# Four-layer transformer forward pass with attention, latent and pooling mixers

A Trainium2 kernel in raw Bass, and a series of changes to it. Each change is traced through the code, then its result is given.

The kernel keeps the residual stream of 256 tokens by 1024 channels in `xT` and runs four layers over it, each a mixer followed by a gated FFN. `SP` streams weight units through three `raw` buffers; `AC` and `DV` split each into a high and a low part held in rings of five, and `PE` forms every split product from three matmuls into PSUM banks. Python code first appends closures to one queue per engine, and `play` emits them inside the block at the end. `do` returns a token of semaphore and count, `wait` turns tokens into `wait_ge`, and these tokens are what orders the engines. The running sums of squares for the norms of `xT` are kept in `ssum`, and in `ssum2` for the pooling mixer's second norm.

## The inputs

The reference program's inputs, by name, type and shape:

~~~text
x: float32 [1, 256, 1024]
norm_mix: float32 [2, 1024]
norm_ffn: float32 [2, 1024]
norm_final: float32 [1024]
a_w_qkv: float32 [1, 1024, 3072]
a_w_o: float32 [1, 1024, 1024]
b_w_in: float32 [1, 1024, 672]
b_q_norm: float32 [1, 384]
b_w_uq: float32 [1, 384, 1536]
b_kv_norm: float32 [1, 256]
b_w_ukv: float32 [1, 256, 2048]
b_w_o: float32 [1, 1024, 1024]
c_w_qkv: float32 [0, 1024, 9216]
c_w_o: float32 [0, 1024, 1024]
d_w_qkv: float32 [0, 1024, 3072]
d_w_o: float32 [0, 1024, 1024]
ffn_w_gate: float32 [2, 1024, 2816]
ffn_conv_w: float32 [2, 3, 2816]
ffn_conv_b: float32 [2, 2816]
ffn_w_up: float32 [2, 1024, 2816]
ffn_w_down: float32 [2, 2816, 1024]
mix_norm_2: float32 [2, 1024]
ffn_norm_2: float32 [2, 1024]
pool_w_2: float32 [1, 4, 256, 256]
pool_b_2: float32 [1, 1024]
pool_scale_2: float32 [1, 1024]
attn_wqkv_2: float32 [1, 1024, 3072]
attn_q_norm_2: float32 [1, 64]
attn_k_norm_2: float32 [1, 64]
attn_rel_bias_2: float32 [1, 16, 513]
attn_wo_2: float32 [1, 1024, 1024]
ffn_w_gate_2: float32 [2, 1024, 2816]
ffn_w_val_2: float32 [2, 1024, 2816]
ffn_conv_w_2: float32 [2, 3, 2816]
ffn_conv_b_2: float32 [2, 2816]
ffn_w_out_2: float32 [2, 2816, 1024]
~~~

## The kernel

This version passes the check below. Parts that the changes do not touch are left out, as marked.

~~~python
from contextlib import ExitStack
import numpy as np
import concourse.bass as bass
from concourse import mybir
F32 = mybir.dt.float32
F32R = mybir.dt.float32r
I32 = mybir.dt.int32
ALU = mybir.AluOpType
ACT = mybir.ActivationFunctionType
AX_X = mybir.AxisListType.X
S, D, KD = 256, 1024, 8
NF = 22
NG = 4
UNIT = 2048
RAW, RING = 3, 5
LOOK = 2
EPS = 1e-6
MAGIC = 1597463007.0
VECS = [("norm_mix", 16), ("norm_ffn", 16), ("norm_final", 8), ("mix_norm_2", 16), ("ffn_norm_2", 16),
        ("pool_b", 8), ("pool_scale", 8), ("b_q_norm", 3), ("b_kv_norm", 2), ("q_norm", 1), ("k_norm", 1),
        ("conv_w", 4 * 3 * NF), ("conv_b", 4 * NF)]
VEC_AT, VEC_N = {}, 0
for _name, _n in VECS:
    VEC_AT[_name] = VEC_N
    VEC_N += _n
CONSTS = [("ident", 128), ("cos0", 128), ("sin0", 128), ("cos1", 64), ("sin1", 64), ("mask0", 384),
          ("mask3", 384)]
CON_AT, CON_N = {}, 0
for _name, _n in CONSTS:
    CON_AT[_name] = CON_N
    CON_N += _n
def unit_plan():
    plan = []
    def qkv(name):
        unit = lambda part, g: plan.append((name, part * 4 + g, KD, 256))
        unit(1, 0)
        unit(0, 0)
        for g in range(4):
            if g < 3:
                unit(1, g + 1)
                unit(0, g + 1)
            unit(2, g)
    def out(name):
        for m in range(4):
            plan.append((name, m, KD, 256))
    def ffn(layer):
        for i in range(11):
            plan.append((f"gate{layer}", i, KD, 256))
            plan.append((f"up{layer}", i, KD, 256))
        for m in range(4):
            for c, nk in enumerate((8, 8, 6)):
                plan.append((f"down{layer}_{c}", m, nk, 256))
    qkv("a_qkv")
    out("a_o")
    ffn(0)
    plan.append(("b_in", 0, KD, 256))
    plan.append(("b_in", 1, KD, 256))
    plan.append(("b_in2", 0, KD, 160))
    for g in range(4):
        plan.append(("b_uq", g, 3, 384))
        plan.append(("b_ukv", g, 2, 512))
    out("b_o")
    ffn(1)
    plan.append(("pool", 0, KD, 256))
    ffn(2)
    qkv("d_qkv")
    out("d_o")
    ffn(3)
    return plan
class Engine:
    def __init__(self, name, sem):
        self.name, self.sem, self.n, self.queue, self.seen = name, sem, 0, [], {}
    def wait(self, *tokens):
        for t in tokens:
            if t is None:
                continue
            sem, value = t
            if self.seen.get(id(sem), 0) < value:
                self.seen[id(sem)] = value
                self.queue.append(lambda e, sem=sem, value=value: e.wait_ge(sem, value))
    def do(self, fn, *tokens):
        self.wait(*tokens)
        self.n += 1
        self.queue.append(lambda e: fn(e).then_inc(self.sem, 1))
        return (self.sem, self.n)
    def quiet(self, fn, *tokens):
        self.wait(*tokens)
        self.queue.append(fn)
    def now(self):
        return (self.sem, self.n)
    def play(self, e):
        for fn in self.queue:
            fn(e)
def build(nc, dram, out):
    plan = unit_plan()
    with ExitStack() as ctx:
        def sb(name, shape, dt=F32, stack=ctx):
            return stack.enter_context(nc.sbuf_tensor(name, shape, dt))
        def sem(name):
            return ctx.enter_context(nc.semaphore(name))
        PE = Engine("pe", sem("s_pe"))
        AC = Engine("act", sem("s_act"))
        DV = Engine("dve", sem("s_dve"))
        PO = Engine("pool", sem("s_pool"))
        SP = Engine("sp", sem("s_sp"))
# ... lines 106 to 110 left out
        wlo = [sb(f"wlo{i}", [128, UNIT], F32R) for i in range(RING)]
        xT = sb("xT", [128, KD, S])
        xh = sb("xh", [128, KD, S], F32R)
        xl = sb("xl", [128, KD, S], F32R)
        con = sb("con", [128, CON_N])
        vec = sb("vec", [128, VEC_N])
# ... lines 117 to 160 left out
        bank = [ctx.enter_context(nc.psum_tensor(f"bank{i}", [128, 512], F32)) for i in range(4)]
        SB = ctx.enter_context(nc.psum_tensor("SB", [128, 2, 512], F32))
        TB = ctx.enter_context(nc.psum_tensor("TB", [128, 2, 512], F32))
        def cst(name):
            n = dict(CONSTS)[name]
            return con[:, CON_AT[name]:CON_AT[name] + n]
        def vcol(name, i):
            return vec[:, VEC_AT[name] + i:VEC_AT[name] + i + 1]
        ident = cst("ident")
        t_x, t_x2, t_vec, t_con = (s_x, 16), (s_x2, 16), (s_vec, 16), (s_con, 16)
        SP.quiet(lambda e: e.dma_start(vec[:, :], dram["vec"]).then_inc(s_vec, 16))
        SP.quiet(lambda e: e.dma_start(xT[:, 0:4, :], dram["x"][:, 0:4, :]).then_inc(s_x, 16))
        t_ones = DV.do(lambda e: e.memset(ones[:, :], 1.0))
        hi_t, lo_t, used = {}, {}, {}
        stream = {"dma": 0, "hi": 0, "lo": 0}
        def load_unit():
            n = stream["dma"]
            if n >= len(plan):
                return
            name, i, nk, w = plan[n]
            SP.wait(lo_t.get(n - RAW))
            SP.quiet(lambda e: e.dma_start(raw[n % RAW][:, 0:nk * w], dram[name][i]).then_inc(s_raw[n % RAW], 16))
            stream["dma"] += 1
        def raw_here(n):
            return (s_raw[n % RAW], 16 * (n // RAW + 1))
        def split_hi():
            n = stream["hi"]
            if n >= len(plan) or (n >= RING and n - RING not in used):
                return False
            _, _, nk, w = plan[n]
            hi_t[n] = AC.do(lambda e: e.activation(whi[n % RING][:, 0:nk * w], raw[n % RAW][:, 0:nk * w], ACT.Copy),
                            raw_here(n), used.get(n - RING))
            stream["hi"] += 1
            return True
        def split_lo():
            n = stream["lo"]
            if n >= stream["hi"]:
                return
            _, _, nk, w = plan[n]
            lo_t[n] = DV.do(lambda e: e.tensor_tensor(wlo[n % RING][:, 0:nk * w], raw[n % RAW][:, 0:nk * w],
                                                      whi[n % RING][:, 0:nk * w].bitcast(F32), ALU.subtract),
                            hi_t[n], raw_here(n), used.get(n - RING))
            stream["lo"] += 1
            load_unit()
        def ahead(n):
            if lazy["on"]:
                ready(n)
                lazy["n"] = n
                return
            while stream["hi"] < n + LOOK + 2 and split_hi():
                if stream["hi"] > 1:
                    split_lo()
            while stream["lo"] < min(stream["hi"], n + LOOK + 1):
                split_lo()
        lazy = {"on": False, "n": 0}
        def catch_up():
            if stream["hi"] < lazy["n"] + LOOK + 2:
                split_hi()
            if stream["lo"] < min(stream["hi"], lazy["n"] + LOOK + 1):
                split_lo()
        def ready(n):
            while stream["lo"] <= n:
                if stream["hi"] <= stream["lo"]:
                    assert split_hi()
                split_lo()
        def unit(n):
            _, _, nk, w = plan[n]
            r = n % RING
            return (whi[r][:, 0:nk * w].rearrange("p (k n) -> p k n", k=nk),
                    wlo[r][:, 0:nk * w].rearrange("p (k n) -> p k n", k=nk))
        at = {"unit": 0}
        def next_unit():
            at["unit"] += 1
            return at["unit"] - 1
        free = [[] for _ in range(4)]
        turn = {"n": 0}
        held = set()
        def take():
            while True:
                b = turn["n"] % 4
                turn["n"] += 1
                if b not in held:
                    return b
        def hold():
            b = take()
            held.add(b)
            return b
        def three(po, ah, al, bh, bl, start, stop, tokens=(), done=False):
            PE.quiet(lambda e: e.matmul(po, ah, bh, start=start, stop=False, skip_group_check=True), *tokens)
            PE.quiet(lambda e: e.matmul(po, ah, bl, start=False, stop=False, skip_group_check=True))
            last = lambda e: e.matmul(po, al, bh, start=False, stop=stop, skip_group_check=True)
            if done:
                return PE.do(last)
            PE.quiet(last)
        def tensorT(n, b, k0, k1, ch_t, act_h, act_l, first, last, kk=0, mt=2):
            wh, wl = unit(n)
            po = bank[b][:, :].rearrange("p (m s) -> p m s", m=2)
            tok = None
            for k in range(k0, k1):
                for m in range(mt):
                    end = last and k == k1 - 1
                    waits = [hi_t[n], lo_t[n], *ch_t(k + kk)] + (free[b] if first and k == k0 and m == 0 else [])
                    tok = three(po[:, m, :], wh[:, k, m * 128:(m + 1) * 128], wl[:, k, m * 128:(m + 1) * 128],
                                act_h[:, k + kk, :], act_l[:, k + kk, :],
                                start=(first and k == k0 and m == 0), stop=end,
                                tokens=waits, done=(k == k1 - 1 and m == mt - 1))
            return tok
        x_t = [None] * KD
        xs_t = [[None, None] for _ in range(KD)]
        def split_x(k, gain, gi):
            g = vcol(gain, gi) if isinstance(gain, str) else gain[:, gi:gi + 1]
            a = AC.do(lambda e: e.activation(xh[:, k, :], xT[:, k, :], ACT.Copy, scale=g), x_t[k], t_vec, PE.now())
            d = DV.do(lambda e: e.scalar_tensor_tensor(out=xl[:, k, :], in0=xT[:, k, :], scalar=g,
                                                       in1=xh[:, k, :].bitcast(F32), op0=ALU.mult,
                                                       op1=ALU.subtract), a)
            xs_t[k] = [a, d]
        ss_t = {"t": None}
        sq_free = {"t": None}
        def squares(c):
            if c == 0:
                ss_t["t"] = AC.do(lambda e: e.activation(ssum[:, :, :], xT[:, 0:2, :], ACT.Square),
                                  x_t[0], x_t[1], PE.now())
                return
            a = AC.do(lambda e: e.activation(sq[:, :, :], xT[:, 2 * c:2 * c + 2, :], ACT.Square),
                      x_t[2 * c], x_t[2 * c + 1], sq_free["t"])
            ss_t["t"] = sq_free["t"] = DV.do(
                lambda e: e.tensor_tensor(ssum[:, :, :], ssum[:, :, :], sq[:, :, :], ALU.add), a, ss_t["t"])
        ss2 = {"t": None, "sq": None}
        def scaled_squares(c):
            dst = ssum2 if c == 0 else sq2
            for m in range(2):
                a = AC.do(lambda e, m=m: e.activation(dst[:, m, :], xT[:, 2 * c + m, :], ACT.Square,
                                                      scale=vcol("norm_final", 2 * c + m)), x_t[2 * c + m],
                          ss2["sq"], t_vec)
            ss2["t"] = a if c == 0 else DV.do(lambda e: e.tensor_tensor(ssum2[:, :, :], ssum2[:, :, :], sq2[:, :, :],
                                                                        ALU.add), a, ss2["t"])
            ss2["sq"] = ss2["t"] if c else None
        def rsqrt(v, y, t, tok):
            tok = DV.do(lambda e: e.tensor_scalar(t.bitcast(I32), v.bitcast(I32), 1, None,
                                                  ALU.logical_shift_right), tok)
            tok = DV.do(lambda e: e.tensor_scalar(y.bitcast(I32), t.bitcast(I32), -1.0, MAGIC, ALU.mult,
                                                  ALU.add), tok)
            for _ in range(3):
                tok = DV.do(lambda e: e.scalar_tensor_tensor(out=t, in0=y, scalar=-0.5, in1=v, op0=ALU.mult,
                                                             op1=ALU.mult), tok)
                tok = DV.do(lambda e: e.tensor_tensor(t, t, y, ALU.mult), tok)
                tok = DV.do(lambda e: e.scalar_tensor_tensor(out=y, in0=t, scalar=1.5, in1=y, op0=ALU.add,
                                                             op1=ALU.mult), tok)
            return tok
        s_free, tb_free = {"t": []}, {"t": []}
        rcol, rv, rt = small[:, 0, 0:2], small[:, 1, 0:2], small[:, 2, 0:2]
        r_t = {"col": None, "row": None}
        def token_sums(src, dst, tok):
            for h in range(2):
                for c in range(2):
                    fn = lambda e, h=h, c=c: e.matmul(dst[:, h:h + 1], src[:, c, h * 128:(h + 1) * 128],
                                                      ones[:, 0:1], start=(h == 0 and c == 0), stop=(c == 1),
                                                      skip_group_check=True)
                    if h == 1 and c == 1:
                        return PE.do(fn)
                    PE.quiet(fn, tok, t_ones, *s_free["t"])
        def rms_col():
            m = token_sums(ssum, SB[:, 0, :], ss_t["t"])
            v = DV.do(lambda e: e.tensor_scalar(rv, SB[:, 0, 0:2], 1.0 / D, EPS, ALU.mult, ALU.add), m, AC.now(),
                      PE.now())
            s_free["t"] = [v]
            r_t["col"] = rsqrt(rv, rcol, rt, v)
        def rms_row(col=None, row=None, q=0):
            col = rcol if col is None else col
            row = rb if row is None else row
            for h in range(2):
                t = DV.do(lambda e, h=h: e.tensor_scalar(dg[:, h, :], ident, col[:, h:h + 1], None, ALU.mult),
                          r_t["col"], t_con, PE.now())
            PE.quiet(lambda e: e.matmul(TB[:, q, 0:128], ones[:, :], dg[:, 0, :], start=True, stop=True,
                                        skip_group_check=True), t, *tb_free["t"])
            m = PE.do(lambda e: e.matmul(TB[:, q, 128:256], ones[:, :], dg[:, 1, :], start=True, stop=True,
                                         skip_group_check=True))
            r_t["row"] = DV.do(lambda e: e.tensor_copy(row[:, :], TB[:, q, 0:256]), m)
            tb_free["t"] = [r_t["row"]]
        def residual(b, c, tok, gain=None, gi=0, sums=True):
            r = DV.do(lambda e: e.tensor_tensor(xT[:, 2 * c:2 * c + 2, :].rearrange("p k s -> p (k s)"),
                                                bank[b][:, :], xT[:, 2 * c:2 * c + 2, :].rearrange("p k s -> p (k s)"),
                                                ALU.add), tok, *xs_t[2 * c], *xs_t[2 * c + 1], AC.now())
            free[b] = [r]
            x_t[2 * c] = x_t[2 * c + 1] = r
            if sums:
                squares(c)
            if sums == 2:
                scaled_squares(c)
            if gain is not None:
                for k in (2 * c, 2 * c + 1):
                    split_x(k, gain, gi + k)
        def ffn(layer, func, next_gain, next_gi, sums=True):
            cw = lambda tap, f: vcol("conv_w", (layer * 3 + tap) * NF + f)
            cb = lambda f: vcol("conv_b", layer * NF + f)
            late = []
            xw = lambda k: xs_t[k]
            for i in range(2):
                pads = DV.do(lambda e, i=i: e.memset(gp[i][:, :, 0:2], 0.0), PE.now(), AC.now())
            conv = [None, None]
            hs_t = [[None, None] for _ in range(NF)]
            def evacuate(i, bg, bu, tg, tu, top):
# ... lines 363 to 368 left out
                free[bg] = [d0]
                rest = late.pop(0)() if late else None
                a0 = AC.do(lambda e: e.activation(ct[:, 0, :], g[:, 0, 0:S], ACT.Identity, scale=cw(0, 2 * i),
                                                  bias=cb(2 * i)), d0)
# ... lines 373 to 380 left out
                if rest:
                    rest[1]()
                d1 = DV.do(lambda e: e.tensor_tensor(ub[:, :, :], pu, rbb, ALU.mult), tu)
                free[bu] = [d1]
                for tap in (1, 2):
                    for m, a in ((0, a0), (1, a1)):
                        conv[m] = DV.do(lambda e, tap=tap, m=m: e.scalar_tensor_tensor(
                            out=ct[:, m, :], in0=g[:, m, tap:S + tap], scalar=cw(tap, 2 * i + m), in1=ct[:, m, :],
                            op0=ALU.mult, op1=ALU.add), a, conv[m])
                conv_read[i] = conv[1]
                if stream["hi"] <= top:
# ... lines 392 to 394 left out
                a2 = AC.do(lambda e: e.activation(ct[:, :, :], ct[:, :, :], func), *conv)
                while stream["hi"] <= top and split_hi():
                    if stream["lo"] < stream["hi"] - 1:
                        split_lo()
                def finish():
                    d3 = DV.do(lambda e: e.tensor_tensor(hb[:, :, :], ct[:, :, :], ub[:, :, :], ALU.mult), a2, d1,
                               hs_t[2 * i - 1][0])
                    tk = {}
                    def high():
                        tk["a"] = AC.do(lambda e: e.activation(hh[:, 2 * i:2 * i + 2, :], hb[:, :, :], ACT.Copy), d3)
                    def low():
                        d4 = DV.do(lambda e: e.tensor_tensor(hl[:, 2 * i:2 * i + 2, :], hb[:, :, :],
                                                             hh[:, 2 * i:2 * i + 2, :].bitcast(F32), ALU.subtract),
                                   tk["a"])
                        hs_t[2 * i] = hs_t[2 * i + 1] = [tk["a"], d4]
                    return high, low
                late.append(finish)
            conv_read = {}
            for i in range(11):
                n0, n1_ = next_unit(), next_unit()
                ready(n1_)
                bg, bu = take(), take()
                if i == 0:
                    ready(n1_ + 2)
                    for k in range(KD):
                        tg = tensorT(n0, bg, k, k + 1, xw, xh, xl, k == 0, k == KD - 1)
                        tu = tensorT(n1_, bu, k, k + 1, xw, xh, xl, k == 0, k == KD - 1)
                        if k == KD - 1:
                            rms_col()
                    used[n0] = used[n1_] = tu
                    first = (i, bg, bu, tg, tu, n0 + 6)
                    continue
                else:
                    tg = used[n0] = tensorT(n0, bg, 0, KD, xw, xh, xl, True, True)
                    if i == 1:
                        rms_row()
                        evacuate(*first)
                    tu = used[n1_] = tensorT(n1_, bu, 0, KD, xw, xh, xl, True, True)
                evacuate(i, bg, bu, tg, tu, n0 + 6)
            for fn in late.pop(0)():
                fn()
            for c in range(4):
                b = take()
                k0 = 0
                for j, nk in enumerate((8, 8, 6)):
                    n = next_unit()
                    ahead(n)
                    t = used[n] = tensorT(n, b, 0, nk, lambda k: hs_t[k], hh, hl, j == 0, j == 2, kk=k0)
                    k0 += nk
                residual(b, c, t, next_gain, next_gi, sums)
        def natural(n, banks, act_h, act_l, act_t, halves=None):
            wh, wl = unit(n)
            _, _, nk, w = plan[n]
            toks = []
            for h in (range(2) if halves is None else halves):
                b = banks[h % len(banks)]
                po = bank[b][:, 0:w] if len(banks) == 2 else bank[b][:, h * 256:h * 256 + w]
                new = len(banks) == 2 or h == 0
                for k in range(nk):
                    waits = [hi_t[n], lo_t[n], *act_t(k)] + (free[b] if k == 0 and new else [])
                    sl = slice(h * 128, (h + 1) * 128)
                    tok = three(po, act_h[:, k, sl], act_l[:, k, sl], wh[:, k, :], wl[:, k, :],
                                start=(k == 0), stop=(k == nk - 1), tokens=waits, done=(k == nk - 1))
                toks.append(tok)
            return toks
        def stat(i, j):
            return small[:, 3 + i, 4 * (j % 3):4 * (j % 3) + 4]
        sc_free = [[], [], []]
        pt_t, o_t = {}, {}
        pt_free = {"t": []}
        p_t = {}
        v_t = {}
        def scores(j, heads, scale, mask, m_t):
            sc, mxs, nms, lsum = scs[j % 3], stat(0, j), stat(1, j), stat(2, j)
            for a, (q, k, toks) in enumerate(heads):
                PE.quiet(lambda e, a=a, q=q, k=k: e.matmul(SB[:, a, 0:128], q[:, 0:128], k[:, 0:128], start=True,
                                                           stop=True, skip_group_check=True), *toks, *s_free["t"])
                m = PE.do(lambda e, a=a, q=q, k=k: e.matmul(SB[:, a, 128:384], q[:, 128:256], k[:, 0:256],
                                                            start=True, stop=True, skip_group_check=True))
            d = DV.do(lambda e: e.scalar_tensor_tensor(out=sc[:, :, :], in0=SB[:, :, 0:384], scalar=scale, in1=mask,
                                                       op0=ALU.mult, op1=ALU.add), m, *m_t, *sc_free[j % 3])
            s_free["t"] = [d]
            d1 = DV.do(lambda e: e.tensor_reduce(mxs[:, 0:2], sc[:, :, 0:128], AX_X, ALU.max), d)
# ... lines 478 to 485 left out
        def normalize(j):
            sc, lsum, linv = scs[j % 3], stat(2, j), stat(3, j)
            d = DV.do(lambda e: e.reciprocal(linv, lsum), p_t[j])
            for a in range(2):
                for h, sl in ((0, slice(0, 128)), (1, slice(128, 384))):
                    x = DV.do(lambda e, a=a, h=h, sl=sl: e.tensor_scalar(
                        sc[:, a, sl], sc[:, a, sl], linv[:, 2 * h + a:2 * h + a + 1], None, ALU.mult), d)
            p_t[j] = x
        def transposes(j):
            sc = scs[j % 3]
            for a in range(2):
                for c in range(3):
                    m = PE.do(lambda e, a=a, c=c: e.transpose(TB[:, a, c * 128:(c + 1) * 128],
                                                              sc[:, a, c * 128:(c + 1) * 128], ident),
                              p_t[j], *tb_free["t"])
            sc_free[j % 3] = [m]
            x = AC.do(lambda e: e.activation(pt[:, :, :], TB[:, :, 0:384], ACT.Copy), m, *pt_free["t"])
            tb_free["t"] = [x]
            pt_t[j] = x
        def values(j):
            b = take()
            for a in range(2):
                o = slice(64 * a, 64 * a + 64)
                col = slice((2 * j + a) * 64, (2 * j + a) * 64 + 64)
                PE.quiet(lambda e, a=a, o=o, col=col: e.matmul(bank[b][o, 0:128], vv[:, 0, col], pt[:, a, 0:128],
                                                               start=True, stop=True, skip_group_check=True),
                         pt_t[j], *v_t[j // 2], *free[b])
                PE.quiet(lambda e, a=a, o=o, col=col: e.matmul(bank[b][o, 128:256], vv[:, 0, col], pt[:, a, 128:256],
                                                               start=True, stop=False, skip_group_check=True))
                m = PE.do(lambda e, a=a, o=o, col=col: e.matmul(bank[b][o, 128:256], vv[:, 1, col],
                                                                pt[:, a, 256:384], start=False, stop=True,
                                                                skip_group_check=True))
            pt_free["t"] = [m]
# ... lines 519 to 522 left out
            o_t[j] = [a_, d_]
        def project_out(gain, gi, sums=True):
            n0, n1_ = next_unit(), next_unit()
            bb = [None, None]
            st = {}
            ow = lambda k: o_t[k]
            def piece(ks):
                def run():
                    for k in ks:
                        if k == 0:
                            ahead(n0)
                            ahead(n1_)
                            st["b"] = (hold(), hold())
                        b0, b1 = st["b"]
                        st["t0"] = tensorT(n0, b0, k, k + 1, ow, oh, ol, k == 0, k == KD - 1)
                        st["t1"] = tensorT(n1_, b1, k, k + 1, ow, oh, ol, k == 0, k == KD - 1)
                return run
            def finish():
                used[n0] = used[n1_] = st["t1"]
                held.clear()
                ready(n0 + 5)
                for c in (2, 3):
                    n = next_unit()
                    b = take()
                    t = used[n] = tensorT(n, b, 0, KD, ow, oh, ol, True, True)
                    if c == 2:
                        residual(st["b"][0], 0, st["t1"], gain, gi, sums)
                        residual(st["b"][1], 1, st["t1"], gain, gi, sums)
                    residual(b, c, t, gain, gi, sums)
            return (lambda ks: piece(ks)()), finish
        def heads_mixer(kind, gain, gi):
            last = {}
            rc = {}
            def begin():
                rms_col()
                if kind == 0:
                    for h in range(2):
                        for nm, c in (("cos0", 0), ("sin0", 1)):
                            rc["t"] = DV.do(lambda e, h=h, nm=nm, c=c: e.tensor_scalar(
                                crs[:, c, h, :], cst(nm)[:, h * 64:(h + 1) * 64], rcol[:, h:h + 1], None, ALU.mult),
                                r_t["col"], t_con)
# ... lines 564 to 668 left out
            def pair_heads(j):
                g, c = j // 2, j % 2
                tk = [tt_t[g, 0], tt_t[g, 1]]
                return [(qT[g % 2][64 * a:64 * a + 64, c, :], kT[g % 2][64 * a:64 * a + 64, c, :], tk)
                        for a in range(2)]
            def mask_of(j):
                if kind == 0:
                    return cst("mask0").unsqueeze(1).to_broadcast([128, 2, 384]), [t_con]
                g, c = j // 2, j % 2
                return bm[g % 2][:, 2 * c:2 * c + 2, :], [bm_t[g]]
# ... lines 679 to 682 left out
            def slots_of(g):
                v = groups[g][0]
                if g == 3:
                    return [[v(2, 0)], [v(2, 1)], []]
                half, turn_over = groups[g + 1] = group(g + 1)
                return [[half(1, 0)], [half(1, 1)], [half(0, 0)], [half(0, 1), turn_over(1)], [v(2, 0)],
                        [turn_over(0), v(2, 1)]]
            sc_free[0] = sc_free[1] = sc_free[2] = [PE.now()]
            weave(slots_of, pair_heads, 0.125, mask_of, gain, gi, sc_read)
        def weave(slots_of, pair_heads, scale, mask_of, gain, gi, sc_read):
            def run(pieces):
                for p in pieces:
                    p()
# ... lines 696 to 730 left out
            finish()
        def latent_mixer(gain, gi):
            tcol = small[:, 12, 0:4]
            c_t = {}
# ... lines 735 to 848 left out
            def pair_heads(j):
                g, c = j // 2, j % 2
                tk = [tt_t[g, 0, c], tt_t[g, 1, c]]
                return [(qM[g % 2][:, 2 * c + a, :], kM[g % 2][:, 2 * c + a, :], tk) for a in range(2)]
# ... lines 853 to 858 left out
        def latent_chunks(tok, chunks):
            for c in chunks:
                b = take()
                for h in range(2):
                    m = PE.do(lambda e, h=h, c=c, b=b: e.transpose(bank[b][:, h * 128:(h + 1) * 128],
                                                                   cc[:, h, c * 128:(c + 1) * 128], ident),
                              tok, t_con, *free[b])
                g = vcol("b_q_norm", c) if c < 3 else vcol("b_kv_norm", c - 3)
                a = AC.do(lambda e, c=c, b=b, g=g: e.activation(ch[:, c, :], bank[b][:, 0:256], ACT.Copy, scale=g), m)
                d = DV.do(lambda e, c=c, b=b, g=g: e.scalar_tensor_tensor(
                    out=cl[:, c, :], in0=bank[b][:, 0:256], scalar=g, in1=ch[:, c, :].bitcast(F32), op0=ALU.mult,
                    op1=ALU.subtract), a)
                free[b] = [a, d]
                cs_t[c] = [a, d]
        gg, bs = small[:, 7, 0:8], small[:, 8, 0:8]
        def pool_gains():
            v = lambda name: vec[:, VEC_AT[name]:VEC_AT[name] + 8]
            DV.do(lambda e: e.tensor_tensor(gg, v("norm_final"), v("mix_norm_2"), ALU.mult), t_vec)
            t = DV.do(lambda e: e.tensor_tensor(bs, v("pool_b"), v("pool_scale"), ALU.mult))
            AC.wait(t)
            SP.wait(PE.now(), AC.now(), DV.now(), PO.now())
            SP.quiet(lambda e: e.dma_start(wins[:, :, :], dram["win"]).then_inc(s_win, 16))
        def pool_mixer(next_gain, next_gi):
            n = next_unit()
            wh, wl = unit(n)
            done_t = {}
            def product(g):
                b = take()
                for k in (2 * g, 2 * g + 1):
                    for h in range(2):
                        sl = slice(h * 128, (h + 1) * 128)
                        t = three(bank[b][:, h * 256:(h + 1) * 256], xh[:, k, sl], xl[:, k, sl], wh[:, k, :],
                                  wl[:, k, :], start=(k == 2 * g and h == 0), stop=(k == 2 * g + 1),
                                  tokens=[hi_t[n], lo_t[n], *xs_t[k], *free[b]],
                                  done=(k == 2 * g + 1 and h == 1))
                done_t[g] = (b, t)
            product(0)
            product(1)
            t1 = token_sums(ssum, SB[:, 0, :], ss_t["t"])
            t2 = token_sums(ssum2, SB[:, 1, :], ss2["t"])
            product(2)
            product(3)
            used[n] = done_t[3][1]
            va, ra, ta = small[:, 4, 0:4], small[:, 5, 0:4], small[:, 6, 0:4]
            d = DV.do(lambda e: e.tensor_scalar(va[:, 0:2], SB[:, 0, 0:2], 1.0 / D, EPS, ALU.mult, ALU.add), t1)
            d2 = DV.do(lambda e: e.tensor_scalar(va[:, 2:4], SB[:, 1, 0:2], 1.0 / D, None, ALU.mult), t2)
            s_free["t"] = [d, d2]
            d = DV.do(lambda e: e.scalar_tensor_tensor(out=va[:, 2:4], in0=va[:, 0:2], scalar=EPS, in1=va[:, 2:4],
                                                       op0=ALU.mult, op1=ALU.add), d, d2)
            r_t["col"] = rsqrt(va, ra, ta, d)
            rms_row(ra, rb, 0)
            z_t = {}
            for g in range(NG):
                b, t = done_t[g]
                for h in range(2):
                    z_t[g] = AC.do(lambda e, g=g, h=h, b=b: e.activation(
                        zz[:, h, g * 256:(g + 1) * 256], bank[b][:, h * 256:(h + 1) * 256], ACT.Copy,
                        scale=ra[:, 2 + h:3 + h]), t, r_t["col"], PE.now())
                free[b] = [z_t[g]]
            t_win = (s_win, 16)
            for g in range(NG):
                b = take()
                for m in range(2):
                    ch_ = slice(g * 256 + m * 128, g * 256 + (m + 1) * 128)
                    PE.quiet(lambda e, g=g, m=m, b=b, ch_=ch_: e.matmul(
                        bank[b][:, m * 256:(m + 1) * 256], zz[:, 0, ch_], wins[:, g, 0:256], start=(m == 0),
                        stop=False, skip_group_check=True), z_t[g], t_win, *free[b])
                    t = PE.do(lambda e, g=g, m=m, b=b, ch_=ch_: e.matmul(
                        bank[b][:, m * 256 + 128:(m + 1) * 256], zz[:, 1, ch_], wins[:, g, 256:384], start=False,
                        stop=True, skip_group_check=True))
                done_t[g] = (b, t)
            for g in range(NG):
                b, t = done_t[g]
                two_ = xT[:, 2 * g:2 * g + 2, :]
                rbb = rb[:, :].unsqueeze(1).to_broadcast([128, 2, S])
                d = DV.do(lambda e, two_=two_: e.tensor_tensor(two_, two_, rbb, ALU.mult), r_t["row"], *xs_t[2 * g],
                          *xs_t[2 * g + 1], AC.now())
                for k in (2 * g, 2 * g + 1):
                    x_t[k] = DV.do(lambda e, k=k: e.tensor_scalar(xT[:, k, :], xT[:, k, :], vcol("norm_final", k),
                                                                  bs[:, k:k + 1], ALU.mult, ALU.add), d)
                for m, k in ((0, 2 * g), (1, 2 * g + 1)):
                    x_t[k] = DV.do(lambda e, k=k, m=m, b=b: e.scalar_tensor_tensor(
                        out=xT[:, k, :], in0=bank[b][:, m * 256:(m + 1) * 256], scalar=vcol("pool_scale", k),
                        in1=xT[:, k, :], op0=ALU.mult, op1=ALU.add), t, x_t[k])
                free[b] = [x_t[2 * g + 1]]
                for k in (2 * g, 2 * g + 1):
                    split_x(k, next_gain, next_gi + k)
                squares(g)
        load_unit()
        SP.quiet(lambda e: e.dma_start(xT[:, 4:8, :], dram["x"][:, 4:8, :]).then_inc(s_x2, 16))
        load_unit()
        load_unit()
        SP.quiet(lambda e: e.dma_start(con[:, :], dram["con"]).then_inc(s_con, 16))
        for k in range(KD):
            x_t[k] = t_x if k < 4 else t_x2
        for k in range(4):
            split_x(k, "norm_mix", k)
        ready(0)
        for k in range(4, KD):
            split_x(k, "norm_mix", k)
        ready(1)
        for c in range(4):
            squares(c)
        heads_mixer(0, "norm_ffn", 0)
        ffn(0, ACT.Gelu, "norm_mix", 8)
        latent_mixer("norm_ffn", 8)
        pool_gains()
        ffn(1, ACT.Gelu, gg, 0, sums=2)
        pool_mixer("ffn_norm_2", 0)
        ffn(2, ACT.Silu, "mix_norm_2", 8)
        heads_mixer(3, "ffn_norm_2", 8)
        ffn(3, ACT.Silu, None, 0)
        SP.wait(*x_t)
        SP.quiet(lambda e: e.dma_start(out, xT[:, :, :]).then_inc(s_out, 16))
        SP.quiet(lambda e: e.wait_ge(s_out, 16))
        block = ctx.enter_context(nc.Block())
        @block.sync
        def _(e):
            SP.play(e)
        @block.scalar
        def _(e):
            AC.play(e)
        @block.vector
        def _(e):
            DV.play(e)
        @block.gpsimd
        def _(e):
            PO.play(e)
        @block.tensor
        def _(e):
            PE.play(e)
def lay_units(w, cols, nk=None):
    k, n = w.shape
    v = w.reshape(k // 128, 128, n // cols, cols)
    return np.ascontiguousarray(v.transpose(2, 1, 0, 3)).reshape(n // cols, 128, k // 128 * cols)
def chan(v):
    return np.ascontiguousarray(v.reshape(-1, 128).T)
def constants():
    def rope(dim):
        inv = np.float32(10000.0) ** (-np.arange(0, dim, 2, dtype=np.float32) / np.float32(dim))
        ang = np.arange(S, dtype=np.float32)[:, None] * inv[None, :].astype(np.float32)
        c, s = np.cos(ang).astype(np.float32), np.sin(ang).astype(np.float32)
        lay = lambda a: a.reshape(2, 128, dim).transpose(1, 0, 2).reshape(128, 2 * dim)
        return lay(np.concatenate([c, c], 1)), lay(np.concatenate([-s, s], 1))
# ... lines 1003 to 1012 left out
def windows():
    src, dst = np.arange(S)[:, None], np.arange(S)[None, :]
    both = []
    for w in (2, 4, 8, 16):
        a = np.where((src <= dst) & (src > dst - w), 1.0 / np.minimum(dst + 1, w), 0.0) - np.eye(S)
        both.append(np.concatenate([a[0:128], a[128:256, 128:256]], 1))
    return np.ascontiguousarray(np.stack(both, 1), dtype=np.float32)
def kernel(**inputs):
# ... lines 1021 to 1055 left out
    dram = {k: nc.dram_tensor(f"in_{k}", v.shape, mybir.dt.from_np(v.dtype), kind="ExternalInput").ap()
            for k, v in a.items()}
    out = nc.dram_tensor("out_0", (128, KD, S), F32, kind="ExternalOutput").ap()
# ... lines 1059 to 1063 left out
~~~

## The check

Each version is built for the chip and then run in the instruction-level simulator with its race detector on. The run must end, and the outputs must be finite and agree with the reference within bounds. A version can fail by a data race (a PSUM bank conflict among them), a semaphore race, a deadlock, NaN or inf, wrong values, a read of memory that it has not written, or a refusal by the build. The simulator fills memory that was never written with NaN and refuses most reads of bytes that still belong to an earlier tile.

## Change 1, to the kernel above

This one passes the check and is taken as given; a later change starts from it.

~~~diff
--- before.py
+++ after.py
@@ -267,16 +267,20 @@
             return tok
         x_t = [None] * KD
         xs_t = [[None, None] for _ in range(KD)]
-        def split_x(k, gain, gi):
+        def split_x_hi(k, gain, gi):
             g = vcol(gain, gi) if isinstance(gain, str) else gain[:, gi:gi + 1]
             a = AC.do(lambda e: e.activation(xh[:, k, :], xT[:, k, :], ACT.Copy, scale=g), x_t[k], t_vec, PE.now())
-            d = DV.do(lambda e: e.scalar_tensor_tensor(out=xl[:, k, :], in0=xT[:, k, :], scalar=g,
-                                                       in1=xh[:, k, :].bitcast(F32), op0=ALU.mult,
-                                                       op1=ALU.subtract), a)
-            xs_t[k] = [a, d]
-        ss_t = {"t": None}
+            def low():
+                d = DV.do(lambda e: e.scalar_tensor_tensor(out=xl[:, k, :], in0=xT[:, k, :], scalar=g,
+                                                           in1=xh[:, k, :].bitcast(F32), op0=ALU.mult,
+                                                           op1=ALU.subtract), a)
+                xs_t[k] = [a, d]
+            return low
+        def split_x(k, gain, gi):
+            split_x_hi(k, gain, gi)()
+        ss_t, ss2 = {"t": None}, {"t": None, "sq": None}
         sq_free = {"t": None}
-        def squares(c):
+        def squares(c, later=False):
             if c == 0:
                 ss_t["t"] = AC.do(lambda e: e.activation(ssum[:, :, :], xT[:, 0:2, :], ACT.Square),
                                   x_t[0], x_t[1], PE.now())
~~~

## Change 2, on top of change 1

~~~diff
--- before.py
+++ after.py
@@ -284,12 +284,16 @@
             if c == 0:
                 ss_t["t"] = AC.do(lambda e: e.activation(ssum[:, :, :], xT[:, 0:2, :], ACT.Square),
                                   x_t[0], x_t[1], PE.now())
-                return
-            a = AC.do(lambda e: e.activation(sq[:, :, :], xT[:, 2 * c:2 * c + 2, :], ACT.Square),
-                      x_t[2 * c], x_t[2 * c + 1], sq_free["t"])
-            ss_t["t"] = sq_free["t"] = DV.do(
-                lambda e: e.tensor_tensor(ssum[:, :, :], ssum[:, :, :], sq[:, :, :], ALU.add), a, ss_t["t"])
-        ss2 = {"t": None, "sq": None}
+                return lambda: None
+            dst = sq2 if later and c == 2 else sq
+            a = AC.do(lambda e: e.activation(dst[:, :, :], xT[:, 2 * c:2 * c + 2, :], ACT.Square),
+                      x_t[2 * c], x_t[2 * c + 1], sq_free["t"], ss2["t"])
+            def add():
+                ss_t["t"] = sq_free["t"] = DV.do(
+                    lambda e: e.tensor_tensor(ssum[:, :, :], ssum[:, :, :], dst[:, :, :], ALU.add), a, ss_t["t"])
+            if later:
+                return add
+            add()
         def scaled_squares(c):
             dst = ssum2 if c == 0 else sq2
             for m in range(2):
~~~

`squares` can now return its `ssum` addition as `add`, picks `sq2` for a deferred `c == 2`, and also waits on `ss2["t"]`, whose second definition goes. Two things are to be checked: whether the token in `ss2["t"]` always belongs to work that can finish before that wait, and whether existing calls still queue each addition before `sq` is next written.

`ss2["t"]` is `None` until `ffn(1, ..., sums=2)`, and `wait` skips `None`. There, `residual` calls `squares(c)` before `scaled_squares(c)`, so the token seen at `c` belongs to `scaled_squares(c - 1)`: an `AC` count for `c` = 1, a `DV` count for `c` = 2 and 3. That `DV` addition waits on `a`, an activation appended to `AC` ahead of the new Square. Each token names an operation appended earlier, so no wait can close a circle. After `ffn(1)` the token stays at the last count, and since the semaphore only grows, later waits on it are met. The dictionary itself is the one from the tuple line with `ss_t`, shared by all users.

Every existing call leaves `later` at `False`. `dst` is then `sq`, and `add()` runs inside the same call, so the `DV` addition is appended directly after its Square and sets `sq_free["t"]`. The next Square into `sq` waits on that token. `dst` and `a` are local to each call, and the `lambda: None` returned for `c` = 0 is ignored.

Verdict: it passes the check.

Result: the version passed the check.

## Change 3, to the kernel above

~~~diff
--- before.py
+++ after.py
@@ -33,13 +33,9 @@
     plan = []
     def qkv(name):
         unit = lambda part, g: plan.append((name, part * 4 + g, KD, 256))
-        unit(1, 0)
-        unit(0, 0)
         for g in range(4):
-            if g < 3:
-                unit(1, g + 1)
-                unit(0, g + 1)
-            unit(2, g)
+            for part in (1, 0, 2):
+                unit(part, g)
     def out(name):
         for m in range(4):
             plan.append((name, m, KD, 256))
~~~

`qkv` in `unit_plan` now lists parts 1, 0 and 2 of each group together, instead of placing the next group's parts 1 and 0 before part 2. Two things are to be checked: whether each unit that `heads_mixer` takes holds the part and group it is multiplied as, and whether `used[n - RING]` is recorded before `split_hi` needs that ring slot.

`next_unit` hands out 0, 1, 2 and so on, and `unit(n)` takes only `nk` and `w` from `plan[n]`. In the printed code the name and index are read by `load_unit`, in `dram[name][i]`. `slots_of(g)` lists `half(1, 0)` to `half(0, 1)` of `group(g + 1)` before `v(2, 0)` of `groups[g]`, the order that the removed lines of `qkv` followed: unit 2 is part 1 of group 1, unit 3 part 0 of group 1, unit 4 part 2 of group 0.

With `part * 4 + g`, the new plan puts indices 8, 5, 1 at units 2, 3, 4, where the mixer's order needs 5, 1, 8. Units 2 to 10 all hold a wrong part or group; of the first twelve, only 0, 1 and 11 agree.

For the ring, every `qkv` entry still has `KD` and 256, and `split_hi` tests `n - RING not in used` by number alone. The numbers are used and recorded in the same order, so no assertion or wait changes and nothing stops the run. Both calls of `heads_mixer` multiply by the wrong weights, and the output is wrong.

Verdict: it gives wrong values.

Result: the version gave wrong values.

~~~text
output 0 (1, 256, 1024): relative error 1.409e+00 (under 2e-2 is asked for); farthest at (0, 207, 943): -38.075313568115234 for 44.56040954589844
~~~

## Change 4, on top of change 2

~~~diff
--- before.py
+++ after.py
@@ -935,23 +935,31 @@
                         bank[b][:, m * 256 + 128:(m + 1) * 256], zz[:, 1, ch_], wins[:, g, 256:384], start=False,
                         stop=True, skip_group_check=True))
                 done_t[g] = (b, t)
+            row_t, x0_t = r_t["row"], {}
+            rbb = rb[:, :].unsqueeze(1).to_broadcast([128, 2, S])
             for g in range(NG):
+                E = DV if g < 2 else PO
+                x0_t[g] = E.do(lambda e, g=g: e.tensor_tensor(xT[:, 2 * g:2 * g + 2, :], xT[:, 2 * g:2 * g + 2, :],
+                                                              rbb, ALU.mult), row_t, *xs_t[2 * g],
+                               *xs_t[2 * g + 1], ss_t["t"], ss2["t"])
+            for k in range(KD):
+                x_t[k] = DV.do(lambda e, k=k: e.tensor_scalar(xT[:, k, :], xT[:, k, :], vcol("norm_final", k),
+                                                              bs[:, k:k + 1], ALU.mult, ALU.add), x0_t[k // 2])
+            def join(g):
                 b, t = done_t[g]
-                two_ = xT[:, 2 * g:2 * g + 2, :]
-                rbb = rb[:, :].unsqueeze(1).to_broadcast([128, 2, S])
-                d = DV.do(lambda e, two_=two_: e.tensor_tensor(two_, two_, rbb, ALU.mult), r_t["row"], *xs_t[2 * g],
-                          *xs_t[2 * g + 1], AC.now())
-                for k in (2 * g, 2 * g + 1):
-                    x_t[k] = DV.do(lambda e, k=k: e.tensor_scalar(xT[:, k, :], xT[:, k, :], vcol("norm_final", k),
-                                                                  bs[:, k:k + 1], ALU.mult, ALU.add), d)
                 for m, k in ((0, 2 * g), (1, 2 * g + 1)):
                     x_t[k] = DV.do(lambda e, k=k, m=m, b=b: e.scalar_tensor_tensor(
                         out=xT[:, k, :], in0=bank[b][:, m * 256:(m + 1) * 256], scalar=vcol("pool_scale", k),
                         in1=xT[:, k, :], op0=ALU.mult, op1=ALU.add), t, x_t[k])
                 free[b] = [x_t[2 * g + 1]]
-                for k in (2 * g, 2 * g + 1):
-                    split_x(k, next_gain, next_gi + k)
-                squares(g)
+            for g in range(NG):
+                join(g)
+                lows = [split_x_hi(k, next_gain, next_gi + k) for k in (2 * g, 2 * g + 1)]
+                add = squares(g, later=True)
+                if g:
+                    behind()
+                behind = lambda lows=lows, add=add: [fn() for fn in (*lows, add)]
+            behind()
         load_unit()
         SP.quiet(lambda e: e.dma_start(xT[:, 4:8, :], dram["x"][:, 4:8, :]).then_inc(s_x2, 16))
         load_unit()
~~~

In `pool_mixer` the `rbb` multiplies move ahead of the joins, two of them onto `PO`, with `ss_t` and `ss2` tokens replacing `AC.now()`, and the low splits and square additions run one group behind. Two things are to be checked: whether those tokens cover every earlier read of `xT` on `AC`, and whether `sq` and `sq2` are rewritten only after the deferred `add` has read them.

In `ffn(1)`, `residual` calls `squares(c)`, `scaled_squares(c)`, then `split_x`. `ss2["t"]` is the `DV` addition for `c` = 3, which waited on the last scaled Square on `AC`. The Trainium skill's page "PSUM — Partial Sum Buffer" says the ScalarE queue is strict FIFO, so that count covers all Squares and the high splits of chunks 0 to 5. Chunks 6 and 7 are covered by `xs_t[6]` and `xs_t[7]`. The activations into `zz` read banks, not `xT`. `row_t` covers `rb` and earlier `DV` work, and the `PO` multiplies touch SBUF only; each `tensor_scalar` waits on `x0_t[k // 2]`.

The Square for `g` = 1 writes `sq` after `sq_free["t"]` of `ffn(1)`. The one for `g` = 2 writes `sq2`, after `ss2["t"]`, the last reader of `sq2`. `behind()` then queues the addition for `g` = 1 and renews `sq_free["t"]`, on which the `g` = 3 Square into `sq` waits. `lows` and `add` are default arguments, and the final `behind()` queues group 3, so all `xs_t` and `ss_t` are set before `ffn(2)`.

Verdict: it passes the check.

Result: the version passed the check.
